# A change to a kernel

A Trainium2 kernel in Tile. Each change is traced through the code before it is run; then its result is given, and at the end why.

## The inputs

From the reference program:

~~~python
D_MODEL = 1024
BATCH = 1
SEQ = 512
DEPTH = 1
MEM_LEN = 256
HEAD_DIM = 64
ATTN_WIDTH = D_MODEL // 2
N_Q_HEADS = ATTN_WIDTH // HEAD_DIM
N_KV_HEADS = N_Q_HEADS // 4
Q_PER_KV = N_Q_HEADS // N_KV_HEADS
WINDOW = 128
BLOCK = 128
CONV_CH = D_MODEL // 4
CONV_WIDTH = 31
MEM_WIDTH = D_MODEL // 4
N_MEM_HEADS = MEM_WIDTH // HEAD_DIM
MIX_WIDTH = ATTN_WIDTH + CONV_CH + MEM_WIDTH
ROPE_THETA = 500000.0
ROPE_DIM = HEAD_DIM // 4
D_FF = 256 * math.ceil(8 * D_MODEL / 3 / 256)
EPS = 1e-6
Q_COLS = N_Q_HEADS * HEAD_DIM
KV_COLS = N_KV_HEADS * HEAD_DIM
GLU_COLS = 2 * CONV_CH
MQ_COLS = N_MEM_HEADS * HEAD_DIM
IN_COLS = Q_COLS + 2 * KV_COLS + GLU_COLS + MQ_COLS
SPLITS = [Q_COLS, Q_COLS + KV_COLS, Q_COLS + 2 * KV_COLS, Q_COLS + 2 * KV_COLS + GLU_COLS]
DEPTH_2 = 2
N_MIXERS = 2
N_HEADS = 16
N_KV_HEADS_2 = 4
GROUP = N_HEADS // N_KV_HEADS_2
IDX_HEADS = 8
IDX_DIM = 64
TOPK_MAX = 256
Q_BLOCK = 128
ROPE_THETA_2 = 10000.0
CONV_WIDTH_2 = 3
NORM_EPS = 1e-6
def setup_inputs(seed=0):
    out = dict(first_inputs(seed))
    for name, value in second_inputs(seed + 1).items():
        if name != "x":
            out[name + "_2"] = value
    return out
def setup_inputs(seed=0):
    import zlib
    import numpy as np
    out = dict(_drawn_inputs(seed))
    spreads = {}
    factors = {'g_q': 7.972,
     'g_k': 7.877,
     'sinks': 64.0,
     'b_dw': 3.859,
     'g_conv_ln': 2.918,
     'b_conv_ln': 8.0,
     'g_mem': 8.0,
     'g_mq': 8.0,
     'g_mk': 8.0,
     'norm1_g_2': 4.602,
     'norm2_g_2': 7.299,
     'attn_q_norm_g_2': 8.0,
     'attn_k_norm_g_2': 8.0,
     'idx_k_ln_g_2': 8.0,
     'idx_k_ln_b_2': 8.0}
    for name, (base, spread) in spreads.items():
        noise = np.random.default_rng([zlib.crc32(name.encode()), seed]).standard_normal(out[name].shape)
        drawn = base * np.exp(spread * noise) if base else spread * noise
        out[name] = __import__('jax').numpy.asarray(drawn.astype(out[name].dtype))
    for name, factor in factors.items():
        out[name] = (out[name] * factor).astype(out[name].dtype)
    return out
~~~

## The kernel

This version passes the check below.

~~~python
from contextlib import ExitStack
import concourse.bass as bass
import concourse.tile as tile
from concourse import mybir
F32 = mybir.dt.float32
F32R = mybir.dt.float32r
I32 = mybir.dt.int32
AF = mybir.ActivationFunctionType
OP = mybir.AluOpType
AX = mybir.AxisListType
P = 128
T = 512
NB = 4
D = 1024
KD = 8
DFF = 2816
KF = 22
MEM = 256
HD = 64
GROUPS = ((0, 8), (8, 8), (16, 6))
EPS = 1e-6
NEG = -1e30
TAKEN = -3e38
TOPK = 128
NBUF = 19
AH = 1
AD = 2
WPRI = 0
NRAW = 6
NW = 5
HT = T // 2
HALVES = (slice(0, HT), slice(HT, T))
INV_FREQ_1 = [1.0, 0.1939227432012558, 0.03760603070259094, 0.007292664609849453, 0.0014142135623842478,
              0.00027424818836152554, 5.3182957344688475e-05, 1.0313385246263351e-05]
INV_FREQ_2 = [1.0, 0.7498942017555237, 0.5623413324356079, 0.4216965138912201, 0.3162277638912201,
              0.23713737726211548, 0.17782793939113617, 0.1333521455526352, 0.10000000149011612,
              0.0749894231557846, 0.05623413249850273, 0.04216964915394783, 0.03162277489900589,
              0.023713737726211548, 0.017782794311642647, 0.013335213996469975, 0.009999999776482582,
              0.007498942315578461, 0.005623413249850273, 0.0042169648222625256, 0.003162277629598975,
              0.0023713738191872835, 0.0017782794311642647, 0.0013335214462131262, 0.0010000000474974513,
              0.0007498941849917173, 0.000562341301701963, 0.0004216965171508491, 0.0003162277571391314,
              0.00023713737027719617, 0.00017782794020604342, 0.0001333521504420787]
NF1, NF2 = 8, 32
NF = NF1 + NF2
MAGIC = 12582912.0
INV_2PI = 0.15915494309189535
PI2_A = 6.28125
PI2_B = 0.0019350051879882812
PI2_C = 3.0199159819e-07
HALF_PI = 1.5707963267948966
PI_IN = 3.1415925
VEC = {}
_n = 0
for _name, _w in (
    ("g_ffn1", 8), ("g_mix", 8), ("g_mem", 8), ("g_ffn2", 8), ("norm1", 16), ("norm2", 16), ("ada_b", 96),
    ("b_dw", 2), ("g_ln", 2), ("b_ln", 2), ("w_dw", 62), ("conv_w", 24), ("gq_rest", 1), ("gk_rest", 1), ("g_mq", 1),
    ("g_mk", 1), ("gq", 16), ("gk", 16), ("gq2", 64), ("gk2", 64), ("gi", 64), ("bi", 64), ("sinks", 8),
):
    VEC[_name] = (_n, _n + _w)
    _n += _w
NVEC = _n
NCONST = 128 + 256 + NF
def body(tc, io, out, upto=None):
    nc = tc.nc
    ctx = ExitStack()
    with ctx:
        def pool(name, **kw):
            return ctx.enter_context(tc.tile_pool(name=name, **kw))
        one = pool("one", bufs=1)
        wp = pool("wp", bufs=1)
        yp = pool("yp", bufs=8)
        bp = pool("bp", bufs=NBUF)
        sp = pool("sp", bufs=1)
        pp = pool("pp", bufs=1, space=bass.MemoryType.PSUM)
        def btile(shape=(P, T), dt=F32, name="b"):
            return bp.tile(list(shape), dt, tag="b", name=name, bufs=NBUF)
        def ytile(shape=(P, NB, T), dt=F32R, name="y"):
            return yp.tile(list(shape), dt, tag="y", name=name, bufs=8)
        def small(w, name, bufs=4, dt=F32):
            return sp.tile([P, w], dt, tag=name, name=name, bufs=bufs)
        def acc(shape=(P, T), name="acc"):
            return pp.tile(list(shape), F32, tag="acc", name=name, bufs=4)
        def aux(shape=(P, T), name="aux"):
            return pp.tile(list(shape), F32, tag="aux", name=name, bufs=4)
        act = nc.scalar.activation
        tt = nc.vector.tensor_tensor
        ts = nc.vector.tensor_scalar
        stt = nc.vector.scalar_tensor_tensor
        mm = nc.tensor.matmul
        const = one.tile([P, NCONST], F32, name="const")
        vec = one.tile([P, NVEC], F32, name="vec")
        posi = one.tile([P, 2 * NB], I32, name="posi")
        nc.sync.dma_start(out=vec, in_=io["vec"])
        x = [one.tile([P, T], F32, name=f"x{k}") for k in range(KD)]
        ident = const[:, 0:128]
        band = const[:, 128:384]
        causal = const[:, 256:384]
        invf = const[:, 384:384 + NF]
        ones = one.tile([P, 1], F32, name="ones")
        nc.vector.memset(ones, 1.0)
        mhalf = one.tile([P, 64], F32, name="mhalf")
        nc.gpsimd.memset(mhalf, -0.5)
        def V(name, i=None, n=1):
            a, b = VEC[name]
            return vec[:, a:b] if i is None else vec[:, a + i:a + i + n]
        def split_hi(hi, src, scale=None, bias=None):
            if bias is not None:
                act(hi, src, AF.Identity, bias=bias)
            elif scale is not None:
                act(hi, src, AF.Copy, scale=scale)
            else:
                act(hi, src, AF.Copy)
        def split_lo(lo, src, hi, scale=None, bias=None):
            h = hi.bitcast(F32)
            if bias is not None:
                stt(out=lo, in0=src, scalar=bias, in1=h, op0=OP.add, op1=OP.subtract)
            elif scale is not None:
                stt(out=lo, in0=src, scalar=scale, in1=h, op0=OP.mult, op1=OP.subtract)
            else:
                tt(lo, src, h, op=OP.subtract)
        def split(hi, lo, src, **kw):
            split_hi(hi, src, **kw)
            split_lo(lo, src, hi, **kw)
        def weights(ap, n=1024, pool_lo=False):
            with tc.high_priority(offset=WPRI):
                return weights_(ap, n, pool_lo)
        def weights_(ap, n, pool_lo):
            raw = wp.tile([P, 1024], F32, tag="raw", name="raw", bufs=NRAW)
            hi = wp.tile([P, 1024], F32R, tag="whi", name="whi", bufs=NW)
            lo = wp.tile([P, 1024], F32R, tag="wlo", name="wlo", bufs=NW)
            nc.sync.dma_start(out=raw[:, 0:n], in_=ap)
            split_hi(hi[:, 0:n], raw[:, 0:n])
            if pool_lo:
                nc.gpsimd.tensor_tensor(lo[:, 0:n], raw[:, 0:n], hi[:, 0:n].bitcast(F32), op=OP.subtract)
            else:
                split_lo(lo[:, 0:n], raw[:, 0:n], hi[:, 0:n])
            return hi, lo
        def mm3(o, ah, al, bh, bl, first, last):
            mm(o, ah, bh, start=first, stop=False)
            mm(o, ah, bl, start=False, stop=False)
            mm(o, al, bh, start=False, stop=last)
        def rsqrt(dst, var, n):
            nc.gpsimd.tensor_tensor(dst, var, mhalf[:, 0:n], op=OP.pow)
        def bc(ap, shape, axis):
            return ap.unsqueeze(axis).to_broadcast(list(shape))
        class Pair:
            def __init__(self, hi, lo):
                self.hi, self.lo = hi, lo
        class Chunks:
            def __init__(self, n=KD, name="h"):
                self.t = [(ytile(name=name + "hi"), ytile(name=name + "lo")) for _ in range(n // NB)]
            def hi(self, k):
                return self.t[k // NB][0][:, k % NB, :]
            def lo(self, k):
                return self.t[k // NB][1][:, k % NB, :]
        def feat_part(o, w, h, n, c, order=None):
            hi, lo = w
            order = order or range(n)
            for i, k in enumerate(order):
                r = slice(k * P, (k + 1) * P)
                mm3(o[:, c], hi[:, r], lo[:, r], h.hi(k)[:, c], h.lo(k)[:, c], i == 0, i == n - 1)
        def feat(ap, h, n=KD, halves=False, w=None, order=None):
            w = w or weights(ap, n * P)
            o = acc()
            for c in HALVES if halves else (slice(0, T),):
                feat_part(o, w, h, n, c, order)
            return o
        def toks(aps, h, cols, nb=NB, halves=False, pool_lo=False):
            o = [acc() for _ in range(nb)]
            aps = [aps[i] for i in range(4)]
            ws = [None] * 4
            for bs in (range(0, 2), range(2, 4)) if halves else (range(nb),):
                for i, ap in enumerate(aps):
                    if ws[i] is None:
                        ws[i] = weights(ap, pool_lo=pool_lo)
                    hi, lo = ws[i]
                    for j in range(2):
                        k = 2 * i + j
                        c = slice(j * cols, (j + 1) * cols)
                        for b in bs:
                            r = slice(b * P, (b + 1) * P)
                            mm(o[b][:, 0:cols], h.hi(k)[:, r], hi[:, c], start=(k == 0), stop=False)
                            mm(o[b][:, 0:cols], h.lo(k)[:, r], hi[:, c], start=False, stop=False)
                            mm(o[b][:, 0:cols], h.hi(k)[:, r], lo[:, c], start=False, stop=(k == KD - 1))
            return o
        class Norm:
            def __init__(self, g, shift=None, src=None, nt=T):
                self.g, self.shift, self.nt = g, shift, nt
                self.src = src or x
                self.ss = self.h = self.R = None
            def alloc(self):
                if self.h is None:
                    self.h = Chunks()
            def squares(self, m, c):
                if self.ss is None:
                    self.ss = btile(name="ss")
                    self.r = small(NB, "rstd")
                if m == 0:
                    act(self.ss[:, c], self.src[m][:, c], AF.Square)
                else:
                    sq = btile(name="sq")
                    act(sq[:, c], self.src[m][:, c], AF.Square)
                    tt(self.ss[:, c], self.ss[:, c], sq[:, c], op=OP.add)
            def chunk(self, m, c):
                if self.shift is None:
                    self.alloc()
                    split(self.h.hi(m)[:, c], self.h.lo(m)[:, c], self.src[m][:, c], scale=self.g[:, m:m + 1])
                else:
                    self.squares(m, c)
            def rstd(self, c):
                b0, b1 = c.start // P, c.stop // P
                s = aux([P, NB], name="ssum")
                for b in range(b0, b1):
                    mm(s[:, b:b + 1], self.ss[:, b * P:(b + 1) * P], ones, start=(b == b0), stop=(b == b1 - 1))
                v = small(NB, "var")
                ts(v[:, b0:b1], s[:, b0:b1], 1.0 / D, EPS, op0=OP.mult, op1=OP.add)
                rsqrt(self.r[:, b0:b1], v[:, b0:b1], b1 - b0)
            def wide(self, c):
                rb = aux(name="rb")
                for b in range(c.start // P, c.stop // P):
                    nc.tensor.transpose(rb[:, b * P:(b + 1) * P], self.r[:, b:b + 1].to_broadcast([P, P]), ident)
                return rb
            def late(self, wide=True):
                c = slice(0, self.nt)
                for m in range(KD):
                    self.squares(m, c)
                self.rstd(c)
                if wide:
                    self.R = btile(name="R")
                    act(self.R, self.wide(c), AF.Copy)
            def finish(self, c):
                if self.shift is None:
                    return
                self.rstd(c)
                rb = self.wide(c)
                self.alloc()
                for m in range(KD):
                    t = btile(name="nt")
                    stt(out=t[:, c], in0=self.src[m][:, c], scalar=self.g[:, m:m + 1], in1=rb[:, c], op0=OP.mult, op1=OP.mult)
                    split(self.h.hi(m)[:, c], self.h.lo(m)[:, c], t[:, c], bias=self.shift[:, m:m + 1])
        crow = one.tile([P, D], F32, name="crow")
        mod = [one.tile([P, 48], F32, name=f"mod{i}") for i in range(2)]
        gm = [[one.tile([P, KD], F32, name=f"gm{i}{j}") for j in range(2)] for i in range(2)]
        def ada_steps():
            for i in range(2):
                for s in range(6):
                    for m in range(KD):
                        raw = wp.tile([P, 1024], F32, tag="raw", name="raw", bufs=NRAW)
                        nc.sync.dma_start(out=raw, in_=io["ada_w"][i, s * KD + m])
                        nc.vector.tensor_tensor_reduce(out=raw, in0=raw, in1=crow, scale=1.0, scalar=0.0, op0=OP.mult,
                                                       op1=OP.add, accum_out=mod[i][:, s * KD + m:s * KD + m + 1])
                        if m == KD - 1:
                            c = slice(s * KD, (s + 1) * KD)
                            tt(mod[i][:, c], mod[i][:, c], V("ada_b", i * 48 + s * KD, KD), op=OP.add)
                            if s in (1, 4):
                                j, nm = (0, "norm1") if s == 1 else (1, "norm2")
                                stt(out=gm[i][j], in0=mod[i][:, c], scalar=1.0, in1=V(nm, i * KD, KD),
                                    op0=OP.add, op1=OP.mult)
                        yield
        ada = ada_steps()
        def ada_go(n):
            for _ in range(n):
                if next(ada, "end") == "end":
                    return
        def mod_part(i, s):
            return mod[i][:, s * KD:(s + 1) * KD]
        def project(wpieces, n, src, coef, nxt, order=None):
            s = [coef if isinstance(coef, float) else coef[:, m:m + 1] for m in range(KD)]
            def update(m, o, c):
                stt(out=x[m][:, c], in0=o[:, c], scalar=s[m], in1=x[m][:, c], op0=OP.mult, op1=OP.add)
                if nxt is not None:
                    nxt.chunk(m, c)
            full = slice(0, T)
            for m in range(KD // 2):
                update(m, feat(wpieces[m], src, n, order=order), full)
            ws = [weights(wpieces[m], n * P) for m in range(KD // 2, KD)]
            for c in HALVES:
                for w, m in zip(ws, range(KD // 2, KD)):
                    o = acc()
                    feat_part(o, w, src, n, c)
                    update(m, o, c)
                if nxt is not None:
                    nxt.finish(c)
        def ffn(norm, wg, wu, wd, coef, nxt, ada_n=0, ada_from=0, w0=None, side={}):
            h = norm.h
            for gi, (k0, n) in enumerate(GROUPS):
                hid = Chunks(name="hid")
                for m in range(k0, k0 + n):
                    gp = feat(wg[m], h, halves=(m == 0), w=w0 if m == 0 else None)
                    up = feat(wu[m], h, halves=True) if m == 0 else None
                    if m == 0 and norm.shift is None:
                        norm.late()
                    R = norm.R
                    s = btile(name="s")
                    if R is not None:
                        tt(s, gp, R, op=OP.mult)
                        act(s, s, AF.Silu)
                    else:
                        act(s, gp, AF.Silu)
                    if m:
                        up = feat(wu[m], h)
                    if R is not None:
                        tt(s, s, R, op=OP.mult)
                    tt(s, s, up, op=OP.mult)
                    split(hid.hi(m - k0), hid.lo(m - k0), s)
                    if m >= ada_from:
                        ada_go(ada_n)
                    if m in side:
                        side[m]()
                pieces = [wd[m, :, k0 * P:(k0 + n) * P] for m in range(KD)]
                if gi < len(GROUPS) - 1:
                    for m in range(KD):
                        o = feat(pieces[m], hid, n)
                        stt(out=x[m], in0=o, scalar=coef if isinstance(coef, float) else coef[:, m:m + 1], in1=x[m],
                            op0=OP.mult, op1=OP.add)
                elif nxt is not None:
                    project(pieces, n, hid, coef, nxt)
                else:
                    for m in range(KD):
                        w = weights(pieces[m], n * P)
                        for c in HALVES if m == KD - 1 else (slice(0, T),):
                            o = acc()
                            feat_part(o, w, hid, n, c)
                            stt(out=x[m][:, c], in0=o[:, c], scalar=coef[:, m:m + 1], in1=x[m][:, c], op0=OP.mult, op1=OP.add)
                            nc.sync.dma_start(out=out[m * P:(m + 1) * P, c], in_=x[m][:, c])
        def out_proj(w, y, coef, nxt, order=None):
            project([w[m] for m in range(KD)], KD, y, coef, nxt, order)
        cosb = one.tile([P, NB, NF], F32, name="cosb")
        sinb = one.tile([P, NB, NF], F32, name="sinb")
        t1q = [one.tile([P, NB, NF1], F32, name=f"t1q{i}") for i in range(4)]
        t1k = [one.tile([P, NB, NF1], F32, name=f"t1k{i}") for i in range(4)]
        tabs = {n: (one.tile([P, NB, HD], F32, name=f"C{n}"), one.tile([P, NB, HD], F32, name=f"S{n}")) for n in "qki"}
        def tables():
            posf = small(2 * NB, "posf", 1)
            nc.vector.tensor_copy(posf, posi)
            sh = [P, NB, NF]
            w = NB * NF
            ang = btile(name="ang")[:, 0:w].rearrange("p (b f) -> p b f", b=NB)
            tt(ang[:, :, 0:NF1], bc(posf[:, 0:NB], [P, NB, NF1], 2), bc(invf[:, 0:NF1], [P, NB, NF1], 1), op=OP.mult)
            tt(ang[:, :, NF1:NF], bc(posf[:, NB:2 * NB], [P, NB, NF2], 2), bc(invf[:, NF1:NF], [P, NB, NF2], 1), op=OP.mult)
            for dst, turn in ((sinb, 0.0), (cosb, 0.25)):
                k = btile(name="turns")[:, 0:w].rearrange("p (b f) -> p b f", b=NB)
                r = btile(name="red")[:, 0:w].rearrange("p (b f) -> p b f", b=NB)
                ts(k, ang, INV_2PI, turn, op0=OP.mult, op1=OP.add)
                ts(k, k, MAGIC, None, op0=OP.add)
                ts(k, k, MAGIC, None, op0=OP.subtract)
                stt(out=r, in0=k, scalar=-PI2_A, in1=ang, op0=OP.mult, op1=OP.add)
                stt(out=r, in0=k, scalar=-PI2_B, in1=r, op0=OP.mult, op1=OP.add)
                stt(out=r, in0=k, scalar=-PI2_C, in1=r, op0=OP.mult, op1=OP.add)
                if turn:
                    ts(r, r, HALF_PI, None, op0=OP.add)
                ts(r, r, PI_IN, -PI_IN, op0=OP.min, op1=OP.max)
                act(dst, r, AF.Sin)
            s1 = [P, NB, NF1]
            for tab, g in ((t1q, "gq"), (t1k, "gk")):
                ga, gb = bc(V(g, 0, 8), s1, 1), bc(V(g, 8, 8), s1, 1)
                tt(tab[0], cosb[:, :, 0:NF1], ga, op=OP.mult)
                tt(tab[1], sinb[:, :, 0:NF1], gb, op=OP.mult)
                tt(tab[2], cosb[:, :, 0:NF1], gb, op=OP.mult)
                tt(tab[3], sinb[:, :, 0:NF1], ga, op=OP.mult)
            s2 = [P, NB, NF2]
            c2, s2v = cosb[:, :, NF1:NF], sinb[:, :, NF1:NF]
            for n, g in (("q", "gq2"), ("k", "gk2")):
                ct, st = tabs[n]
                ga, gb = bc(V(g, 0, 32), s2, 1), bc(V(g, 32, 32), s2, 1)
                tt(ct[:, :, 0:32], c2, ga, op=OP.mult)
                tt(ct[:, :, 32:64], c2, gb, op=OP.mult)
                ts(st[:, :, 32:64], s2v, -1.0, None, op0=OP.mult)
                tt(st[:, :, 0:32], st[:, :, 32:64], gb, op=OP.mult)
                tt(st[:, :, 32:64], s2v, ga, op=OP.mult)
            ct, st = tabs["i"]
            nc.vector.tensor_copy(ct[:, :, 0:32], c2)
            nc.vector.tensor_copy(ct[:, :, 32:64], c2)
            ts(st[:, :, 0:32], s2v, -1.0, None, op0=OP.mult)
            nc.vector.tensor_copy(st[:, :, 32:64], s2v)
        def rope16(q, nh, tab):
            sh = [P, NB, nh, NF1]
            v = q.rearrange("p b (h d) -> p b h d", d=HD)
            a, c = v[:, :, :, 0:8], v[:, :, :, 8:16]
            n = NB * nh * NF1
            t = [btile(name="rp")[:, 0:n].rearrange("p (b h f) -> p b h f", b=NB, h=nh) for i in range(4)]
            w = [bc(tab[i], sh, 2) for i in range(4)]
            nc.gpsimd.tensor_tensor(t[0], a, w[0], op=OP.mult)
            nc.gpsimd.tensor_tensor(t[1], c, w[1], op=OP.mult)
            tt(t[2], c, w[2], op=OP.mult)
            tt(t[3], a, w[3], op=OP.mult)
            tt(a, t[0], t[1], op=OP.subtract)
            tt(c, t[2], t[3], op=OP.add)
        def rope64(dst, q, nh, tab, b, mult=None):
            ct, st = tab
            v = q.rearrange("p (h d) -> p h d", d=HD)
            o = dst.rearrange("p (h d) -> p h d", d=HD)
            t = btile(name="rt")[:, 0:nh * HD].rearrange("p (h d) -> p h d", d=HD)
            sh = [P, nh, 32]
            nc.gpsimd.tensor_tensor(t[:, :, 0:32], v[:, :, 32:64], bc(st[:, b, 0:32], sh, 1), op=OP.mult)
            nc.gpsimd.tensor_tensor(t[:, :, 32:64], v[:, :, 0:32], bc(st[:, b, 32:64], sh, 1), op=OP.mult)
            (mult or nc.vector).tensor_tensor(o, v, bc(ct[:, b, :], [P, nh, HD], 1), op=OP.mult)
            tt(o, o, t, op=OP.add)
        def head_squares(v, src, nh, scale=None):
            sq = btile(name="hsq")[:, 0:nh * HD]
            if scale is None:
                act(sq, src, AF.Square)
            else:
                act(sq, src, AF.Square, scale=scale)
            nc.vector.tensor_reduce(v, sq.rearrange("p (h d) -> p h d", d=HD), axis=AX.X, op=OP.add)
        def head_rstd(r, v):
            ts(v, v, 1.0 / HD, EPS, op0=OP.mult, op1=OP.add)
            act(r, v, AF.Sqrt)
            nc.vector.reciprocal(r, r)
            tt(v, v, r, op=OP.mult)
            tt(v, v, r, op=OP.mult)
            ts(v, v, -0.5, 1.5, op0=OP.mult, op1=OP.add)
            tt(r, r, v, op=OP.mult)
        def scale_heads(dst, src, r, nh):
            tt(dst.rearrange("p (h d) -> p h d", d=HD), src.rearrange("p (h d) -> p h d", d=HD),
               bc(r, [P, nh, HD], 2), op=OP.mult)
        def transposes(src, n, name="tp"):
            o = aux([P, NB, P], name=name)
            for i in range(n):
                nc.tensor.transpose(o[:, i, :], src[i], ident)
            return o
        def twice(dst, src, n, r=None):
            o = dst.rearrange("p (h t d) -> p h t d", t=2, d=HD)
            v = src.rearrange("p (h d) -> p h d", d=HD).unsqueeze(2).to_broadcast([P, n, 2, HD])
            if r is None:
                nc.vector.tensor_copy(o, v)
            else:
                tt(o, v, r.unsqueeze(2).unsqueeze(3).to_broadcast([P, n, 2, HD]), op=OP.mult)
        def split_twice(hi, lo, src, n, **kw):
            sh = [P, n, 2, HD]
            v = src.rearrange("p (h d) -> p h d", d=HD).unsqueeze(2).to_broadcast(sh)
            hv = hi.rearrange("p (h t d) -> p h t d", t=2, d=HD)
            lv = lo.rearrange("p (h t d) -> p h t d", t=2, d=HD)
            split_hi(hv, v, **kw)
            for i in range(n):
                split_lo(lv[:, i], v[:, i], hv[:, i], **kw)
        class Attend:
            def __init__(self, heads, qt, kget, nk, mask, sc, negsink, vget, dst, whole=False, act_heads=2):
                self.whole, self.act_heads = whole, act_heads
                self.a = heads, qt, kget, nk, mask, sc, negsink, vget, dst
            def scores(self):
                heads, qt, kget, nk, mask, sc, negsink, vget, dst = self.a
                per = 4 if nk <= 2 * P else 2
                sb = [wp.tile([P, 1024], F32, tag="raw", name="S", bufs=NRAW) for _ in range(4 // per)]
                self.S = S = [sb[i // per][:, (i % per) * nk:(i % per + 1) * nk] for i in range(4)]
                self.src = list(S)
                hp = 2 if nk <= 2 * P else 1
                sets = [[0, 2], [1, 3]] if hp == 2 else [[i] for i in range(4)]
                mx = small(4, "mx", 6)
                for g0 in range(0, len(sets), 2):
                    two = sets[g0:g0 + 2]
                    os = [acc([P, T], name="S") for _ in two]
                    for e in range(hp):
                        c = slice(e * nk, (e + 1) * nk)
                        for step in range(3):
                            for g, o in zip(two, os):
                                qh, ql = qt(heads[g[e]])
                                kh, kl = kget(heads[g[e]])
                                mm(o[:, c], (qh, qh, ql)[step], (kh, kl, kh)[step], start=(e == 0 and step == 0),
                                   stop=(e == hp - 1 and step == 2), skip_group_check=True)
                        for g, o in zip(two, os):
                            i = g[e]
                            if mask is not None:
                                nc.vector.tensor_tensor_reduce(out=S[i], in0=o[:, c], in1=mask, scale=1.0, scalar=TAKEN,
                                                               op0=OP.add, op1=OP.max, accum_out=mx[:, i:i + 1])
                            else:
                                nc.vector.tensor_reduce(mx[:, i:i + 1], o[:, c], axis=AX.X, op=OP.max)
                                self.src[i] = o[:, c]
                self.negm = negm = small(4, "negm", 6)
                stt(out=negm, in0=mx, scalar=-1.0, in1=sc, op0=OP.mult, op1=OP.mult)
                if negsink is not None:
                    tt(negm, negm, negsink, op=OP.min)
            def weigh(self):
                heads, qt, kget, nk, mask, sc, negsink, vget, dst = self.a
                S, negm = self.S, self.negm
                den = small(4, "den", 6)
                for i in range(4):
                    act(S[i], self.src[i], AF.Exp, scale=sc[:, i:i + 1], bias=negm[:, i:i + 1], accum_out=den[:, i:i + 1])
                if negsink is not None:
                    e = small(4, "es", 6)
                    tt(e, negm, negsink, op=OP.subtract)
                    act(e, e, AF.Exp)
                    tt(den, den, e, op=OP.add)
                rec = small(4, "rec", 6)
                nc.vector.reciprocal(rec, den)
                for i in range(4):
                    if i < self.act_heads:
                        act(S[i], S[i], AF.Copy, scale=rec[:, i:i + 1])
                    else:
                        ts(S[i], S[i], rec[:, i:i + 1], None, op0=OP.mult)
            def apply(self):
                heads, qt, kget, nk, mask, sc, negsink, vget, dst = self.a
                S = self.S
                nkb = nk // P
                y = aux(name="y")
                for j0 in range(0, nkb, 2):
                    if self.whole:
                        w = wp.tile([P, 2, T], F32, tag="wlo", name="pt", bufs=NW)
                    else:
                        hi = wp.tile([P, 2, T], F32R, tag="whi", name="pthi", bufs=NW)
                        lo = wp.tile([P, 2, T], F32R, tag="wlo", name="ptlo", bufs=NW)
                    for j in range(j0, min(j0 + 2, nkb)):
                        pt = transposes([S[i][:, j * P:(j + 1) * P] for i in range(4)], 4, name="pT")
                        if self.whole:
                            if j % 2:
                                nc.vector.tensor_copy(w[:, j - j0, :], pt.rearrange("p h q -> p (h q)"))
                            else:
                                act(w[:, j - j0, :], pt.rearrange("p h q -> p (h q)"), AF.Copy)
                            for n, (c, v) in enumerate(vget(heads, j)):
                                mm(y[:, c], v, w[:, j - j0, c], start=(j == 0 and n == 0), stop=(j == nkb - 1),
                                   skip_group_check=True)
                            continue
                        split(hi[:, j - j0, :], lo[:, j - j0, :], pt.rearrange("p h q -> p (h q)"))
                        for n, (c, vh, vl) in enumerate(vget(heads, j)):
                            ph, pl = hi[:, j - j0, c], lo[:, j - j0, c]
                            mm(y[:, c], vh, ph, start=(j == 0 and n == 0), stop=False, skip_group_check=True)
                            mm(y[:, c], vl, ph, start=False, stop=False, skip_group_check=True)
                            mm(y[:, c], vh, pl, start=False, stop=(j == nkb - 1), skip_group_check=True)
                yv = y.rearrange("p (c t q) -> p c t q", c=2, t=2)
                for t in range(2):
                    f = slice(t * HD, (t + 1) * HD)
                    split(dst.hi[f], dst.lo[f], yv[f, :, t, :])
        def pipeline(units, ahead=2, side=None):
            n = len(units)
            made = {}
            for u in range(n + ahead):
                if u < n:
                    made[u] = units[u]()
                    made[u].scores()
                if 0 <= u - ahead + 1 < n:
                    made[u - ahead + 1].weigh()
                if 0 <= u - ahead < n:
                    made[u - ahead].apply()
                    made[u - ahead] = None
                if side is not None:
                    side(u)
        mkt = Pair(btile((P, 2, MEM), F32R, "mkthi"), btile((P, 2, MEM), F32R, "mktlo"))
        mv = btile((P, 2, MEM), F32, "mv")
        class MemH:
            t = []
            @staticmethod
            def hi(k):
                return MemH.t[k // 2][0][:, k % 2, :]
            @staticmethod
            def lo(k):
                return MemH.t[k // 2][1][:, k % 2, :]
        def memory_kv():
            src = []
            for i in range(4):
                mx_ = btile((P, 2, MEM), F32, "memx")
                nc.sync.dma_start(out=mx_, in_=io["memt"][i * 256:(i + 1) * 256, :].rearrange("(k p) t -> p k t", p=P))
                src += [mx_[:, 0, :], mx_[:, 1, :]]
                MemH.t.append((btile((P, 2, MEM), F32R, "memhi"), btile((P, 2, MEM), F32R, "memlo")))
            nmem = Norm(V("g_mem"), src=src, nt=MEM)
            nmem.h = MemH
            for m in range(KD):
                nmem.chunk(m, slice(0, MEM))
            nmem.late(wide=False)
            o = toks(io["w_mem_kv"], MemH, T, nb=2)
            for b in range(2):
                r = nmem.r[:, b:b + 1]
                mk = btile(name="mk")[:, 0:MEM]
                act(mk, o[b][:, 0:MEM], AF.Copy, scale=r)
                act(mv[:, b, :], o[b][:, MEM:2 * MEM], AF.Copy, scale=r)
                rk = small(16, "rhead")[:, 0:4]
                head_squares(rk, mk, 4)
                ts(rk, rk, 1.0 / HD, EPS, op0=OP.mult, op1=OP.add)
                rsqrt(rk, rk, 4)
                scale_heads(mk, mk, rk, 4)
                tp = transposes([mk[:, j * P:(j + 1) * P] for j in range(2)], 2)
                s = slice(b * P, (b + 1) * P)
                split(mkt.hi[:, :, s], mkt.lo[:, :, s], tp[:, 0:2, :], scale=V("g_mk"))
        norm_ffn1 = Norm(V("g_ffn1"))
        for m in range(KD):
            nc.sync.dma_start(out=x[m], in_=io["xt"][m * P:(m + 1) * P, :])
            norm_ffn1.chunk(m, slice(0, T))
            if m == 1:
                w0 = weights(io["w_ffn1_gate"][0])
        nc.sync.dma_start(out=const, in_=io["const"])
        nc.sync.dma_start(out=posi, in_=io["pos"])
        nc.sync.dma_start(out=crow, in_=io["c"])
        act(crow, crow, AF.Silu)
        norm_mix = Norm(V("g_mix"))
        ffn(norm_ffn1, io["w_ffn1_gate"], io["w_ffn1_up"], io["w_ffn1_down"], 0.5, norm_mix, ada_n=2, ada_from=2, w0=w0, side={3: memory_kv, 10: tables})
        cacc = []
        def conv_in(i, halves):
            gp = feat(io["w_u"][2 * i], norm_mix.h, halves=halves)
            if norm_mix.R is None:
                norm_mix.late()
            R = norm_mix.R
            sg = btile(name="sg")
            tt(sg, gp, R, op=OP.mult)
            act(sg, sg, AF.Sigmoid)
            tt(sg, sg, R, op=OP.mult)
            ap = feat(io["w_u"][2 * i + 1], norm_mix.h)
            pad = sp.tile([P, 30 + T], F32, tag="pad", name="pad", bufs=2)
            nc.gpsimd.memset(pad[:, 0:30], 0.0)
            tt(pad[:, 30:30 + T], sg, ap, op=OP.mult)
            ca = btile(name="cacc")
            ts(ca, pad[:, 0:T], V("w_dw", i * 31), V("b_dw", i), op0=OP.mult, op1=OP.add)
            cacc.append((ca, pad, i))
        def conv_taps(i, a, b):
            ca, pad, _ = cacc[i]
            for t in range(a, b):
                stt(out=ca, in0=pad[:, t:t + T], scalar=V("w_dw", i * 31 + t), in1=ca, op0=OP.mult, op1=OP.add)
        conv_in(0, True)
        conv_in(1, False)
        vat = ytile((P, NB, 256), F32, name="vat")
        qat, qbt = ytile(dt=F32, name="qat"), ytile(dt=F32, name="qbt")
        ktt = ytile(name="ktt")
        kt = Pair(ktt[:, 0:2, :], ktt[:, 2:4, :])
        nsink = small(8, "nsink", 1)
        ts(nsink, V("sinks"), -1.0, None, op0=OP.mult)
        qa = [qat[:, b, :] for b in range(NB)]
        qb = [qbt[:, b, :] for b in range(NB)]
        hq, hk = small(NB * 8, "hq", 1), small(NB * 6, "hk", 1)
        rq, rk = small(NB * 8, "rq", 1), small(NB * 6, "rk", 1)
        o = toks(io["w_kmv"], norm_mix.h, T)
        for b in range(NB):
            act(qb[b][:, 0:384], o[b][:, 0:384], AF.Copy, scale=norm_mix.r[:, b:b + 1])
            act(vat[:, b, :].rearrange("p (h t d) -> p h t d", t=2, d=HD),
                o[b][:, 384:512].rearrange("p (h d) -> p h d", d=HD).unsqueeze(2).to_broadcast([P, 2, 2, HD]),
                AF.Copy, scale=norm_mix.r[:, b:b + 1])
        for b in range(NB):
            head_squares(hk[:, b * 6:b * 6 + 6], qb[b][:, 0:384], 6)
        rope16(qbt[:, :, 0:128], 2, t1k)
        head_rstd(rk, hk)
        for b in range(NB):
            kn = btile(name="kn")
            twice(kn[:, 0:256], qb[b][:, 0:128], 2, rk[:, b * 6:b * 6 + 2])
            tk = transposes([kn[:, 0:128], kn[:, 128:256]], 2)
            s = slice(b * P, (b + 1) * P)
            split(kt.hi[:, :, s], kt.lo[:, :, s], tk[:, 0:2, :], scale=V("gk_rest"))
        ts(rk, rk, HD ** -0.5, None, op0=OP.mult)
        mqt = []
        for b in range(NB):
            tk = transposes([qb[b][:, 128:256], qb[b][:, 256:384]], 2)
            m = Pair(btile((P, 2, P), F32R, "mqthi"), btile((P, 2, P), F32R, "mqtlo"))
            split(m.hi, m.lo, tk[:, 0:2, :], scale=V("g_mq"))
            mqt.append(m)
        o = toks(io["w_q"], norm_mix.h, T)
        for b in range(NB):
            act(qa[b], o[b], AF.Copy, scale=norm_mix.r[:, b:b + 1])
        for b in range(NB):
            head_squares(hq[:, b * 8:b * 8 + 8], qa[b], 8)
        rope16(qat, 8, t1q)
        head_rstd(rq, hq)
        ts(rq, rq, HD ** -0.5, None, op0=OP.mult)
        yc = Chunks(name="ya")
        def half_of(h):
            return slice((h % 2) * HD, (h % 2 + 1) * HD)
        def swa_units(b):
            s = slice(b * P, (b + 1) * P)
            nk = P if b == 0 else 2 * P
            k0 = max(b - 1, 0)
            made = {}
            def queries():
                if not made:
                    tq = transposes([qa[b][:, j * P:(j + 1) * P] for j in range(4)], 4)
                    made["q"] = Pair(btile((P, NB, P), F32R, "qthi"), btile((P, NB, P), F32R, "qtlo"))
                    split(made["q"].hi, made["q"].lo, tq, scale=V("gq_rest"))
            def q_of(h):
                return made["q"].hi[half_of(h), h // 2, :], made["q"].lo[half_of(h), h // 2, :]
            def k_of(h):
                c = slice(k0 * P, k0 * P + nk)
                return kt.hi[half_of(h), h // 4, c], kt.lo[half_of(h), h // 4, c]
            def v_of(hs, j):
                c = slice((hs[0] // 4) * P, (hs[0] // 4 + 1) * P)
                return [(slice(0, T), vat[:, k0 + j, c])]
            def mq_of(h):
                return mqt[b].hi[half_of(h), h // 2, :], mqt[b].lo[half_of(h), h // 2, :]
            def mk_of(h):
                return mkt.hi[half_of(h), h // 2, :], mkt.lo[half_of(h), h // 2, :]
            def mv_of(hs, j):
                return [(slice(i * 256, (i + 1) * 256), mv[:, j, i * P:(i + 1) * P]) for i in range(2)]
            def window(g):
                def unit():
                    queries()
                    d = Pair(yc.t[0][0][:, 2 * g:2 * g + 2, s], yc.t[0][1][:, 2 * g:2 * g + 2, s])
                    return Attend(list(range(4 * g, 4 * g + 4)), q_of, k_of, nk, causal if b == 0 else band,
                                  rq[:, b * 8 + 4 * g:b * 8 + 4 * g + 4], nsink[:, 4 * g:4 * g + 4], v_of, d, whole=True, act_heads=AH)
                return unit
            def memory():
                return Attend([0, 1, 2, 3], mq_of, mk_of, MEM, None, rk[:, b * 6 + 2:b * 6 + 6], None, mv_of,
                              Pair(yc.t[1][0][:, 2:4, s], yc.t[1][1][:, 2:4, s]), whole=True, act_heads=AH)
            return [memory, window(0), window(1)]
        xn = [btile(name="xn") for _ in range(2)]
        def conv_norm(b):
            s = slice(b * P, (b + 1) * P)
            tc_ = transposes([cacc[i][0][:, s] for i in range(2)], 2)
            st = small(6, "bst")
            nc.vector.bn_stats(out=st, in_=tc_[:, 0:2, :].rearrange("p a b -> p (a b)"))
            mvr = small(2, "bagg")
            nc.vector.bn_aggr(out=mvr, in_=st)
            rs = small(1, "brs")
            ts(rs, mvr[:, 1:2], EPS, None, op0=OP.add)
            rsqrt(rs, rs, 1)
            c = btile(name="cn")[:, 0:256]
            ts(c, tc_[:, 0:2, :].rearrange("p a b -> p (a b)"), mvr[:, 0:1], rs, op0=OP.subtract, op1=OP.mult)
            back = transposes([c[:, 0:P], c[:, P:2 * P]], 2)
            for i in range(2):
                act(xn[i][:, s], back[:, i, :], AF.Copy)
        def beside(u):
            if u < 4:
                for i in range(2):
                    conv_taps(i, 1 + 8 * u, min(31, 9 + 8 * u))
            elif 6 <= u < 10:
                conv_norm(u - 6)
        units = [swa_units(b) for b in range(NB)]
        pipeline([u[0] for u in units] + [w for u in units for w in u[1:]], side=beside, ahead=2)
        for i in range(2):
            act(xn[i], xn[i], AF.Silu, scale=V("g_ln", i), bias=V("b_ln", i))
            split(yc.hi(4 + i), yc.lo(4 + i), xn[i])
        norm_ffn2 = Norm(V("g_ffn2"))
        out_proj(io["w_out"], yc, 1.0, norm_ffn2, order=(6, 7, 0, 1, 2, 3, 4, 5))
        n1 = Norm(gm[0][0], shift=mod_part(0, 0))
        ffn(norm_ffn2, io["w_ffn2_gate"], io["w_ffn2_up"], io["w_ffn2_down"], 0.5, n1, ada_n=3)
        h = n1.h
        qit = Pair(ytile(name="qithi"), ytile(name="qitlo"))
        kit = Pair(btile(dt=F32R, name="kithi"), btile(dt=F32R, name="kitlo"))
        wi = one.tile([P, NB, 8], F32, name="wi")
        o = toks(io["w_qi"], h, T, halves=True)
        for b in range(NB):
            s = slice(b * P, (b + 1) * P)
            q = btile(name="qi")
            act(q, o[b], AF.Copy)
            qr = btile(name="qir")
            rope64(qr, q, 8, tabs["i"], b)
            tq = transposes([qr[:, j * P:(j + 1) * P] for j in range(4)], 4)
            split(qit.hi[:, :, s], qit.lo[:, :, s], tq)
        o = feat(io["w_kiwi"], h)
        kw = btile(name="kw")
        act(kw, o, AF.Copy)
        kwt = transposes([kw[:, b * P:(b + 1) * P] for b in range(NB)], NB)
        for b in range(NB):
            s = slice(b * P, (b + 1) * P)
            act(wi[:, b, :], kwt[:, b, 64:72], AF.Copy, scale=8 ** -0.5 * 64 ** -0.5)
            st = small(6, "bst")
            nc.vector.bn_stats(out=st, in_=kwt[:, b, 0:64])
            mvr = small(2, "bagg")
            nc.vector.bn_aggr(out=mvr, in_=st)
            rs = small(1, "brs")
            ts(rs, mvr[:, 1:2], EPS, None, op0=OP.add)
            rsqrt(rs, rs, 1)
            kn = small(64, "kin", 2)
            ts(kn, kwt[:, b, 0:64], mvr[:, 0:1], rs, op0=OP.subtract, op1=OP.mult)
            tt(kn, kn, V("gi"), op=OP.mult)
            tt(kn, kn, V("bi"), op=OP.add)
            kr = small(64, "kir", 2)
            rope64(kr, kn, 1, tabs["i"], b)
            kd = btile(name="kd")[:, 0:128]
            twice(kd, kr, 1)
            tk = transposes([kd], 1)
            split(kit.hi[:, s], kit.lo[:, s], tk[:, 0, :])
        masks = [causal]
        sel = []
        for b in range(1, NB):
            nk = (b + 1) * P
            s = slice(b * P, (b + 1) * P)
            w = btile(name="score")[:, 0:nk]
            for hh in range(8):
                f = slice((hh % 2) * HD, (hh % 2 + 1) * HD)
                so = aux(name="si")[:, 0:nk]
                mm3(so, qit.hi[f, hh // 2, s], qit.lo[f, hh // 2, s], kit.hi[f, 0:nk], kit.lo[f, 0:nk], True, True)
                r = btile(name="relu")[:, 0:nk]
                act(r, so, AF.Relu)
                if hh == 0:
                    ts(w, r, wi[:, b, 0:1], None, op0=OP.mult)
                else:
                    stt(out=w, in0=r, scalar=wi[:, b, hh:hh + 1], in1=w, op0=OP.mult, op1=OP.add)
            tt(w[:, b * P:nk], w[:, b * P:nk], causal, op=OP.add)
            sel.append(w)
            masks.append(w)
        def topk_rounds():
            for w in sel:
                for _ in range(TOPK // 8):
                    m8 = small(8, "m8", 2)
                    nc.vector.max(out=m8, in_=w)
                    nc.vector.match_replace(out=w, in_to_replace=m8, in_values=w, imm_value=TAKEN)
                    yield
                ts(w, w, 0.5 * TAKEN, NEG, op0=OP.is_gt, op1=OP.mult)
        rounds = topk_rounds()
        def rounds_go(n):
            for _ in range(n):
                if next(rounds, "end") == "end":
                    return
        kt2 = Pair(ytile(name="kt2hi"), ytile(name="kt2lo"))
        v2 = [btile(name="v2") for _ in range(NB)]
        ks = []
        kv, kr4 = small(16, "kv", 1), small(16, "kr4", 1)
        o = toks(io["w_kv2"], h, T)
        for b in range(NB):
            s = slice(b * P, (b + 1) * P)
            k = btile(name="k2")[:, 0:256]
            act(k, o[b][:, 0:256], AF.Copy)
            act(v2[b].rearrange("p (h t d) -> p h t d", t=2, d=HD),
                o[b][:, 256:512].rearrange("p (h d) -> p h d", d=HD).unsqueeze(2).to_broadcast([P, 4, 2, HD]), AF.Copy)
            ks.append(k)
            head_squares(kv[:, b * 4:(b + 1) * 4], k, 4)
            rounds_go(2)
        head_rstd(kr4, kv)
        for b in range(NB):
            s = slice(b * P, (b + 1) * P)
            kr = btile(name="k2r")[:, 0:256]
            rope64(kr, ks[b], 4, tabs["k"], b)
            kd = btile(name="kd")
            twice(kd, kr, 4, kr4[:, b * 4:(b + 1) * 4])
            tk = transposes([kd[:, g * P:(g + 1) * P] for g in range(4)], 4)
            split(kt2.hi[:, :, s], kt2.lo[:, :, s], tk)
            rounds_go(1)
        q2 = [ytile(dt=F32, name="q2") for _ in range(2)]
        qv, sq2 = small(NB * 16, "qv", 1), small(NB * 16, "sq2", 1)
        for i in range(2):
            o = toks(io["w_q2"][4 * i:4 * i + 4], h, T)
            c = slice(i * 32, (i + 1) * 32)
            for b in range(NB):
                act(q2[i][:, b, :], o[b], AF.Copy)
            for b in range(NB):
                head_squares(qv[:, i * 32 + b * 8:i * 32 + (b + 1) * 8], q2[i][:, b, :], 8)
                rope64(q2[i][:, b, :], q2[i][:, b, :], 8, tabs["q"], b, mult=nc.gpsimd)
                rounds_go(2)
            head_rstd(sq2[:, c], qv[:, c])
            ts(sq2[:, c], sq2[:, c], HD ** -0.5, None, op0=OP.mult)
        yd = Chunks(name="yd")
        def dsa_units(b, i):
            s = slice(b * P, (b + 1) * P)
            nk = (b + 1) * P
            made = {}
            def queries():
                if not made:
                    tq = transposes([q2[i][:, b, j * P:(j + 1) * P] for j in range(4)], 4)
                    made["q"] = Pair(btile((P, NB, P), F32R, "qt2hi"), btile((P, NB, P), F32R, "qt2lo"))
                    split(made["q"].hi, made["q"].lo, tq)
            def q_of(h_):
                return made["q"].hi[half_of(h_), (h_ // 2) % 4, :], made["q"].lo[half_of(h_), (h_ // 2) % 4, :]
            def k_of(h_):
                return kt2.hi[half_of(h_), h_ // 4, 0:nk], kt2.lo[half_of(h_), h_ // 4, 0:nk]
            def v_of(hs, j):
                c = slice((hs[0] // 4) * P, (hs[0] // 4 + 1) * P)
                return [(slice(0, T), v2[j][:, c])]
            def four(g):
                def unit():
                    queries()
                    hs = list(range(8 * i + 4 * g, 8 * i + 4 * g + 4))
                    d = Pair(yd.t[i][0][:, 2 * g:2 * g + 2, s], yd.t[i][1][:, 2 * g:2 * g + 2, s])
                    return Attend(hs, q_of, k_of, nk, masks[b][:, 0:nk], sq2[:, i * 32 + b * 8 + 4 * g:i * 32 + b * 8 + 4 * g + 4], None, v_of, d, whole=True, act_heads=AD)
                return unit
            return [four(0), four(1)]
        pipeline([u for b in range(NB) for i in range(2) for u in dsa_units(b, i)],
                 side=lambda u: rounds_go(3), ahead=3)
        ada_go(1000)
        n2 = Norm(gm[0][1], shift=mod_part(0, 3))
        out_proj(io["w_out2"], yd, mod_part(0, 2), n2)
        n3 = Norm(gm[1][0], shift=mod_part(1, 0))
        ffn(n2, io["w_ffn_gate0"], io["w_ffn_up0"], io["w_ffn_down0"], mod_part(0, 5), n3)
        ye = Chunks(name="ye")
        for m in range(KD):
            cp = feat(io["w_bcu"][KD + m], n3.h, halves=(m == 0))
            cs = btile(name="cs")
            act(cs, cp, AF.Copy)
            up = feat(io["w_bcu"][2 * KD + m], n3.h, halves=(m == 0))
            pad = sp.tile([P, 30 + T], F32, tag="pad", name="pad", bufs=2)
            nc.gpsimd.memset(pad[:, 28:30], 0.0)
            tt(pad[:, 30:30 + T], cs, up, op=OP.mult)
            z = btile(name="z")
            act(z, pad[:, 28:28 + T], AF.Copy, scale=V("conv_w", m * 3))
            for t in (1, 2):
                stt(out=z, in0=pad[:, 28 + t:28 + t + T], scalar=V("conv_w", m * 3 + t), in1=z, op0=OP.mult, op1=OP.add)
            bp_ = feat(io["w_bcu"][m], n3.h)
            tt(z, z, bp_, op=OP.mult)
            split(ye.hi(m), ye.lo(m), z)
        n4 = Norm(gm[1][1], shift=mod_part(1, 3))
        out_proj(io["w_out3"], ye, mod_part(1, 2), n4)
        ffn(n4, io["w_ffn_gate1"], io["w_ffn_up1"], io["w_ffn_down1"], mod_part(1, 5), None)
def layout(inputs):
    import numpy as np
    a = {k: np.asarray(v) for k, v in inputs.items()}
    c = np.ascontiguousarray
    def feat(w):
        k, m = w.shape
        return c(w.reshape(k // P, P, m // P, P).transpose(2, 1, 0, 3).reshape(m // P, P, k))
    def toks(w):
        n = w.shape[1]
        return c(w.reshape(4, 2, P, n).transpose(0, 2, 1, 3).reshape(4, P, 2 * n))
    def down(w):
        return feat(w)
    def cols(v):
        return v.reshape(-1, P).T
    def rows(v):
        return np.broadcast_to(v.reshape(1, -1), (P, v.size))
    d = {}
    d["xt"] = c(a["x"][0].T)
    d["memt"] = c(a["mem"][0].T)
    for n in ("ffn1", "ffn2"):
        d[f"w_{n}_gate"] = feat(a[f"w_{n}_gate"][0])
        d[f"w_{n}_up"] = feat(a[f"w_{n}_up"][0])
        d[f"w_{n}_down"] = down(a[f"w_{n}_down"][0])
    w = a["w_in"][0]
    d["w_q"] = toks(w[:, 0:512])
    d["w_kmv"] = toks(np.concatenate([w[:, 512:640], w[:, 1280:1536], w[:, 640:768]], axis=1))
    u = feat(w[:, 768:1280])
    d["w_u"] = c(u[[2, 0, 3, 1]])
    d["w_mem_kv"] = toks(a["w_mem_kv"][0])
    d["w_out"] = feat(a["w_out"][0])
    w = a["attn_w_in_2"][0]
    d["w_q2"] = c(np.concatenate([toks(w[:, 0:512]), toks(w[:, 512:1024])]))
    d["w_kv2"] = toks(w[:, 1024:1536])
    d["w_qi"] = toks(w[:, 1536:2048])
    d["w_kiwi"] = feat(np.concatenate([w[:, 2048:2120], np.zeros((D, P - 72), w.dtype)], axis=1))[0]
    d["w_out2"] = feat(a["attn_w_out_2"][0])
    d["w_bcu"] = feat(a["conv_w_in_2"][0])
    d["w_out3"] = feat(a["conv_w_out_2"][0])
    for i in range(2):
        d[f"w_ffn_gate{i}"] = feat(a["ffn_w_gate_2"][i])
        d[f"w_ffn_up{i}"] = feat(a["ffn_w_up_2"][i])
        d[f"w_ffn_down{i}"] = down(a["ffn_w_down_2"][i])
    d["ada_w"] = c(a["ada_w_2"].reshape(2, D, 48, P).transpose(0, 2, 3, 1))
    d["c"] = c(rows(a["c_2"][0]))
    gq, gk = a["g_q"][0], a["g_k"][0]
    one16 = np.ones(16, gq.dtype)
    v = {
        "g_ffn1": cols(a["g_ffn1"][0]), "g_mix": cols(a["g_mix"][0]), "g_mem": cols(a["g_mem"][0]),
        "g_ffn2": cols(a["g_ffn2"][0]), "norm1": cols(a["norm1_g_2"]), "norm2": cols(a["norm2_g_2"]),
        "ada_b": cols(a["ada_b_2"]), "b_dw": cols(a["b_dw"][0]),
        "g_ln": cols(a["g_conv_ln"][0]), "b_ln": cols(a["b_conv_ln"][0]),
        "w_dw": a["w_dw"][0].reshape(31, 2, P).transpose(2, 1, 0).reshape(P, 62),
        "conv_w": a["conv_w_2"][0].reshape(3, KD, P).transpose(2, 1, 0).reshape(P, 24),
        "gq_rest": np.concatenate([one16, gq[16:], one16, gq[16:]])[:, None],
        "gk_rest": np.concatenate([one16, gk[16:], one16, gk[16:]])[:, None],
        "g_mq": np.concatenate([a["g_mq"][0]] * 2)[:, None], "g_mk": np.concatenate([a["g_mk"][0]] * 2)[:, None],
        "gq": rows(gq[0:16]), "gk": rows(gk[0:16]), "gq2": rows(a["attn_q_norm_g_2"][0]),
        "gk2": rows(a["attn_k_norm_g_2"][0]), "gi": rows(a["idx_k_ln_g_2"][0]), "bi": rows(a["idx_k_ln_b_2"][0]),
        "sinks": rows(a["sinks"][0]),
    }
    d["vec"] = c(np.concatenate([v[n] for n in VEC], axis=1))
    d["pos"] = c(np.concatenate([a["positions"].reshape(NB, P).T, a["positions_2"].reshape(NB, P).T], axis=1))
    q = np.arange(P)[:, None]
    k = np.arange(2 * P)[None, :]
    rel = q + P - k
    const = np.zeros((P, NCONST), np.float32)
    const[:, 0:128] = np.eye(P, dtype=np.float32)
    const[:, 128:384] = np.where((rel >= 0) & (rel < P), 0.0, NEG)
    const[:, 384:] = np.array(INV_FREQ_1 + INV_FREQ_2, np.float32)
    d["const"] = const
    return d
def kernel(**inputs):
    import numpy as np
    import concourse.bacc as bacc
    from concourse.bass_utils import run_bass_kernel_spmd
    arrays = layout(inputs)
    nc = bacc.Bacc("TRN2", target_bir_lowering=False, num_devices=1)
    io = {n: nc.dram_tensor(n, a.shape, mybir.dt.from_np(a.dtype), kind="ExternalInput").ap() for n, a in arrays.items()}
    out = nc.dram_tensor("out_0_dram", (D, T), F32, kind="ExternalOutput").ap()
    with tile.TileContext(nc) as tc:
        body(tc, io, out)
    r = run_bass_kernel_spmd(nc, [arrays], core_ids=[0])
    return np.ascontiguousarray(r.results[0]["out_0_dram"].T)[None]
~~~

## The check

Each version is built for the chip and then run in the instruction-level simulator with its race detector on. The run must end, and the outputs must be finite and agree with the reference within bounds. A version can fail by a data race, a semaphore race, a deadlock, NaN or inf, wrong values, a read of memory that it has not written, or a refusal by the build. The simulator fills memory that was never written with NaN and refuses most reads of bytes that still belong to an earlier tile. Tile gives a tile its slot at its first write; tiles of one tag take their slots in the order in which the code first writes them, while other ready work may be reordered; a deadlock over slots is found when the kernel is built.

## Change 1, to the kernel above

~~~diff
--- before.py
+++ after.py
@@ -707,7 +707,7 @@
             elif 6 <= u < 10:
                 conv_norm(u - 6)
         units = [swa_units(b) for b in range(NB)]
-        pipeline([u[0] for u in units] + [w for u in units for w in u[1:]], side=beside, ahead=2)
+        pipeline([u[0] for u in units] + [w for u in units for w in u[1:]], side=beside, ahead=3)
         for i in range(2):
             act(xn[i], xn[i], AF.Silu, scale=V("g_ln", i), bias=V("b_ln", i))
             split(yc.hi(4 + i), yc.lo(4 + i), xn[i])
@@ -847,7 +847,7 @@
                 return unit
             return [four(0), four(1)]
         pipeline([u for b in range(NB) for i in range(2) for u in dsa_units(b, i)],
-                 side=lambda u: rounds_go(3), ahead=3)
+                 side=lambda u: rounds_go(3))
         ada_go(1000)
         n2 = Norm(gm[0][1], shift=mod_part(0, 3))
         out_proj(io["w_out2"], yd, mod_part(0, 2), n2)
~~~

### Trace

1. Hunk one alters the first `pipeline` call from `ahead=2` to `ahead=3`. It covers 12 units: four memory units, then eight window units. It touches PSUM tag `acc` (4 slots), `aux` (4), SBUF tags `raw` (6) and `wlo` (5), and the small tags `mx`, `negm`, `den`, `rec`, `es` (6 each). Hunk two drops `ahead=3` from the second call, which returns to the default 2. It covers 16 units on the same tags, `es` apart.

2. The loop of the first call runs `made[u].scores()`, then `made[u - ahead + 1].weigh()`, then `apply()` of `u - ahead`. With `ahead=3` the schedule is:
   - u=0: scores 0.
   - u=1: scores 1.
   - u=2: scores 2, weigh 0.
   - u=3: scores 3, weigh 1, apply 0.
   - u=4: scores 4, weigh 2, apply 1.
   - u=5: scores 5, weigh 3, apply 2.
   - u=14: only apply 11.

3. `acc` use per unit: every unit here has nk of 128 or 256, so `hp` is 2 and `sets = [[0, 2], [1, 3]]`. That is one pass with `os = [acc([P, T], name="S") for _ in two]`, two banks. Units 0 to 3 have mask None, so scores runs `nc.vector.tensor_reduce(mx[:, i:i + 1], o[:, c], ...)` and `self.src[i] = o[:, c]`. The banks stay live until `act(S[i], self.src[i], AF.Exp, ...)` in weigh.

4. Does scores 2 stop for good at u=2? Units 0 and 1 hold all four banks, and scores 2 precedes weigh 0 in the code. Weigh 0 needs negm 0, den 0 and a `raw` slot for S0, none of which comes from scores 2. It can be moved ahead, since other ready work may be reordered. The banks of unit 0 then pass to unit 2, and by weigh 1 those of unit 1 pass to unit 3. The early trips close by reordering.

5. The next place is the first write of each `raw` tile. A memory unit does not write S in scores, so its first write is the Exp in weigh. A window unit writes S in scores, through `tensor_tensor_reduce(out=S[i], in0=o[:, c], in1=mask, ...)`. The code order of first writes of `raw` is therefore S0 (u=2), S1 (u=3), S4 (u=4, scores), S2 (u=4, weigh), S5 (u=5, scores), S3 (u=5, weigh), and so on.

6. Can unit 4 obtain its banks? Before its first matmul, units 2 and 3 hold two banks each, all four. Unit 2's banks are freed only after the Exps of weigh 2. The first of these writes S2, whose first write must follow that of S4. S4's first write reads o4, and o4 has no bank. The chain is o4 waits for o2's release, which waits for Exp 2, which waits for S4's first write, which waits for o4. It closes on itself.

7. Could unit 3 free banks instead? Its Exp is the first write of S3, which follows S5 and S2 in the tag order, so it is behind the same stop. Six `raw` slots do not help, because the block is the order of first writes and not a count. No `conv_taps` or `conv_norm` line takes or frees an `acc` tile. The earlier `w_q` tiles are drained by the `act(qa[b], o[b], ...)` copies, and add no spare bank beyond the four.

8. For comparison, with `ahead=2` weigh 2 falls at u=3, before scores 4. The order is S0, S1, S2, S4, S3. At scores 4, unit 2's banks are free and S3 is needed only by o5. S3 follows S4, which has its banks, so no cycle forms. The changed argument is what makes it.

9. Second call: `masks[b][:, 0:nk]` is always given, so every S is written in scores and the `acc` banks are read out there. Even nk of 384 or 512, with two passes of two banks, holds none until weigh. With `ahead=2` fewer S tiles stay live: at most three units of two `raw` tiles, equal to the six slots.

10. Are the top-k masks still finished in time? `rounds_go` has taken 8+4+16 = 28 steps before this pipeline. The side function adds 3 per trip, whatever `ahead` is. Mask 1 needs 17 steps. Mask 2 needs 33, and 52 are done before u=8. Mask 3 needs 49, done before u=12. The loop runs 18 trips, so this place holds.

11. Weighing: no operand, shape or value changes, and hunk two is harmless. The slot cycle among `acc` and `raw` at u=4 of the first pipeline holds on every schedule that keeps the order of first writes per tag, and it is met while the kernel is built. The forecast is a deadlock at build.

Verdict before the run: it deadlocks (chance of passing: 6 in 100).

### Result

The version deadlocked.

~~~text
DeadlockException: Deadlock detected!
Tile pad_12957 (needed by I-12958, InstMemset from kernel.py::863) is waiting for a slot of tag 'pad' (without tag= or offset=, a tile's tag is its name) of pool 'sp' (bufs=2); all of that tag's slots are held by pad_12747, pad_12852.
Tile S_3733 (needed by I-3735, InstMatmult from kernel.py::459) is waiting for a slot of tag 'acc' of pool 'pp' (bufs=4); all of that tag's slots are held by S_3608, S_3609, S_3657, S_3658.
If the tiles on a line above must be live at the same time, raise bufs= for their tag or give some of them another tag.
  line 954, in kernel: with tile.TileContext(nc) as tc:
~~~

## Trying a fix

Step 6 found it: `S_3733` is unit 4's `acc` bank, and holders `S_3608`, `S_3609`, `S_3657`, `S_3658` are units 2 and 3. The `pad_12957` line is likely downstream. The repair must put weigh 2 ahead of scores 4 while keeping both changed `ahead` values.

~~~diff
--- before.py
+++ after.py
@@ -525,9 +525,9 @@
             made = {}
             for u in range(n + ahead):
+                if 0 <= u - ahead + 1 < n:
+                    made[u - ahead + 1].weigh()
                 if u < n:
                     made[u] = units[u]()
                     made[u].scores()
-                if 0 <= u - ahead + 1 < n:
-                    made[u - ahead + 1].weigh()
                 if 0 <= u - ahead < n:
                     made[u - ahead].apply()
~~~

The `raw` order becomes S0, S1, S2, S4, S3, S5: Exp 2 frees two banks before scores 4, and Exp 3 does so before scores 5. At most four S tiles are live in the first call. The second call also moves, but its units still hold at most six `raw` tiles, and every weigh follows its own scores. Values are unchanged. The exactly full six slots are the main remaining risk, with a hidden later deadlock possible. Chance of passing: 90 in 100.

The patched version passed the check.

The run confirms the build and the checked values; the patched version was not run on a chip. The patch cures the fault for the check. Both `ahead` values stay, and `apply` keeps its new distance. Given up is one later `scores` between a unit's `scores` and its `weigh`: the first call has one later `scores` between them again, and the second none. The patch and hunk two passed together, so neither is proven alone. Putting weigh 2 ahead of scores 4 was not the only repair to consider: a tag of their own for the `S` tiles of the memory units would also take S2 out of the order behind S4. That was not run.

## Why change 1 failed

The deciding rule is the check's stated order of first writes within a tag, joined to slots that pass on only after release. A tile whose first write frees a bank must not come, in its tag, after one whose first write needs that bank. Before the change, `ahead=2` protected the lines: unit 2's `weigh` stood at u=3, before unit 4's `scores`.

On a chip. The build stops while the instructions are being ordered, so no program exists and nothing reaches a chip.

The trace in hindsight. Steps 5 and 6 decided it, and they hold: the order of first writes of `raw` and the full `acc` tag together make the cycle. Recounted for step 10: 28 steps of `rounds_go` before the second pipeline, 52 before u=8, 64 before u=12 against 49 needed, and 18 trips. The trace did not foresee the `pad` line, a likely consequence. The patched version keeps `ahead=3` for the first call and the default 2 for the second. It agrees with step 9 that the second call has room, though with `weigh` moved ahead of `scores` there too. It also shows that a distance of three for `apply` alone was not the fault. Step 4 relied on the stated freedom to reorder ready work.

To carry over. When a pipeline distance changes, list per tag the coded order of first writes. Check that no tile whose first write is needed to free a slot of another tag, such as a PSUM bank, comes after a tile whose first write waits for that same slot, especially where some units write in `scores` and others only in `weigh`.
